# A change to a kernel

A Trainium2 kernel in Tile. Each change is traced through the code before it is run; then its result is given, and at the end why.

## The inputs

From the reference program:

~~~python
D_MODEL = 2048
BATCH = 1
SEQ = 256
DEPTH = 1
CHUNK = 64
H_A = 8
DK_A = 128
DV_A = 128
D_A = H_A * DK_A
H_B = 8
DH_B = 128
D_B = H_B * DH_B
N_PAST_CHUNKS = 8
BAND = N_PAST_CHUNKS + 1
REL_FUTURE = CHUNK - 1
REL_PAST = 2 * CHUNK - 1
N_REL = REL_FUTURE + REL_PAST + 1
D_FF = -(-8 * D_MODEL // (3 * 256)) * 256
N_IN = 4 * D_A + 3 * D_B + 2 * D_MODEL
EPS = 1e-6
kernel_name = "hybrid_hgrn2_chunkattn_gated_block"
_drawn_inputs = setup_inputs
def setup_inputs(seed: int = 0) -> dict:
    key = jax.random.key(seed)
    ks = jax.random.split(key, 16)
    f32 = jnp.float32
    def nrm(k, shape, scale):
        return jax.random.normal(k, shape, f32) * scale
    return {
        "x": nrm(ks[0], (BATCH, SEQ, D_MODEL), 1.0),
        "w_in": nrm(ks[1], (DEPTH, D_MODEL, N_IN), D_MODEL ** -0.5),
        "b_gate": nrm(ks[2], (DEPTH, 2 * D_MODEL), 0.02),
        "norm_mix": 1.0 + nrm(ks[3], (DEPTH, D_MODEL), 0.02),
        "norm_ffn": 1.0 + nrm(ks[4], (DEPTH, D_MODEL), 0.02),
        "hgrn_lb_logits": nrm(ks[5], (DEPTH + 1, D_A), 0.5),
        "hgrn_out_gain": 1.0 + nrm(ks[6], (DEPTH, D_A), 0.02),
        "q_gain": 1.0 + nrm(ks[7], (DEPTH, DH_B), 0.02),
        "k_gain": 1.0 + nrm(ks[8], (DEPTH, DH_B), 0.02),
        "rel_bias": nrm(ks[9], (DEPTH, H_B, N_REL), 0.1),
        "w_proj_a": nrm(ks[10], (DEPTH, D_A, D_MODEL), D_A ** -0.5),
        "w_proj_b": nrm(ks[11], (DEPTH, D_B, D_MODEL), D_B ** -0.5),
        "w_out": nrm(ks[12], (DEPTH, D_MODEL, D_MODEL), D_MODEL ** -0.5),
        "w_ffn_in": nrm(ks[13], (DEPTH, D_MODEL, 2 * D_FF), D_MODEL ** -0.5),
        "w_ffn_out": nrm(ks[14], (DEPTH, D_FF, D_MODEL), D_FF ** -0.5),
    }
def setup_inputs(seed=0):
    import zlib
    import numpy as np
    out = dict(_drawn_inputs(seed))
    spreads = {}
    factors = {'b_gate': 8.0,
     'norm_mix': 5.508,
     'norm_ffn': 16.623,
     'hgrn_lb_logits': 2.881,
     'hgrn_out_gain': 7.943,
     'q_gain': 8.0,
     'k_gain': 8.0,
     'rel_bias': 24.472}
    for name, (base, spread) in spreads.items():
        noise = np.random.default_rng([zlib.crc32(name.encode()), seed]).standard_normal(out[name].shape)
        drawn = base * np.exp(spread * noise) if base else spread * noise
        out[name] = __import__('jax').numpy.asarray(drawn.astype(out[name].dtype))
    for name, factor in factors.items():
        out[name] = (out[name] * factor).astype(out[name].dtype)
    return out
~~~

## The kernel

This version passes the check below.

~~~python
from contextlib import ExitStack
import numpy as np
import concourse.bass as bass
import concourse.tile as tile
from concourse import mybir
from concourse.masks import make_identity
from concourse._compat import with_exitstack
F32 = mybir.dt.float32
F32R = mybir.dt.float32r
U32 = mybir.dt.uint32
AF = mybir.ActivationFunctionType
ALU = mybir.AluOpType
AX = mybir.AxisListType
P = 128
T = 256
D = 2048
KD = D // P
DFF = 5632
NJ = DFF // 512
EPS = 1e-6
LEVELS = (64, 32, 16, 8, 4, 2, 1)
NEG = -1e30
LN_MIN = 2.0 ** -64
C_NM, C_NF, C_LB, C_OG, C_QG, C_KG = 0, 16, 32, 48, 56, 57
NPAR = 58
PREP_AHEAD = 500
N_WARM = 5
@with_exitstack
def block_kernel(ctx: ExitStack, tc: tile.TileContext, x, x_t, w_in, w_pa, w_pb, w_out, w_fi, w_fo,
                 params, b_gate, bias, masks, out):
    nc = tc.nc
    cpool = ctx.enter_context(tc.tile_pool(name="cpool", bufs=1))
    wraw_p = ctx.enter_context(tc.tile_pool(name="wraw", bufs=5))
    whi_p = ctx.enter_context(tc.tile_pool(name="whi", bufs=4))
    wlo_p = ctx.enter_context(tc.tile_pool(name="wlo", bufs=4))
    big = ctx.enter_context(tc.tile_pool(name="big", bufs=33))
    small = ctx.enter_context(tc.tile_pool(name="small", bufs=4))
    t2_p = ctx.enter_context(tc.tile_pool(name="t2", bufs=5))
    mm = ctx.enter_context(tc.tile_pool(name="mm", bufs=4, space=bass.MemoryType.PSUM))
    aux = ctx.enter_context(tc.tile_pool(name="aux", bufs=4, space=bass.MemoryType.PSUM))
    uid = [0]
    def nm(s):
        uid[0] += 1
        return f"{s}_{uid[0]}"
    def t4(shape, s, dt=F32):
        return big.tile(shape, dt, tag="t4", name=nm(s))
    def t_small(shape, s):
        return small.tile(shape, F32, tag=s, name=nm(s))
    def t2(shape, s):
        return t2_p.tile(shape, F32, tag="t2", name=nm(s))
    def bank(shape):
        return aux.tile(shape, F32, tag="bank", name=nm("bank"))
    ident = cpool.tile([P, P], F32, tag="ident", name="ident")
    make_identity(nc, ident)
    neg_half = cpool.tile([P, 8], F32, tag="neg_half", name="neg_half")
    nc.gpsimd.memset(neg_half, -0.5)
    nc.scalar.preload_act_table(AF.Exp)
    warm = cpool.tile([P, 512], F32, tag="warm", name="warm")
    nc.vector.memset(warm, 0.0)
    warm_ps = aux.tile([P, 512], F32, tag="bank", name="warm_ps")
    for _ in range(N_WARM):
        nc.tensor.matmul(warm_ps[:, 0:256], lhsT=warm[:, 0:P], rhs=warm[:, 0:256], start=True,
                         stop=True)
    def rsqrt_mean(dst, ss, n):
        w = ss.shape[-1]
        ms = t_small([P, 8], "ms")
        nc.vector.tensor_scalar(ms[:, :w], ss, 1.0 / n, EPS, ALU.mult, ALU.add)
        nc.gpsimd.tensor_tensor(out=dst, in0=ms[:, :w], in1=neg_half[:, :w], op=ALU.pow)
    running = []
    def tick():
        for g in list(running):
            if next(g, None) is None:
                running.remove(g)
    def start(g):
        running.append(g)
    def drain():
        while running:
            tick()
    first_block = [0]
    def fetch(w, nb, kc, n=4, pinned=False):
        raw = wraw_p.tile([P, 4, 512], F32, tag="raw", name=nm("raw"))
        for k in range(0, 4, n):
            sl = slice(k, k + n)
            d = nc.sync.dma_start(out=raw[:, sl, :], in_=w[nb, kc, :, sl, :])
            if pinned:
                tc.keep_in_program_order(d)
        return raw
    def load_weights(w, nb, kc, n=2, raw=None):
        raw = fetch(w, nb, kc) if raw is None else raw
        res = []
        for hf in range(2):
            src = raw[:, 2 * hf:2 * hf + 2, :]
            hi = whi_p.tile([P, 2, 512], F32R, tag="hi", name=nm("whi"))
            lo = wlo_p.tile([P, 2, 512], F32R, tag="lo", name=nm("wlo"))
            for k in range(0, 2, n):
                sl = slice(k, k + n)
                nc.scalar.copy(hi[:, sl, :], src[:, sl, :])
                nc.vector.tensor_tensor(out=lo[:, sl, :], in0=src[:, sl, :],
                                        in1=hi[:, sl, :].bitcast(F32), op=ALU.subtract)
            res += [(hi[:, 0, :], lo[:, 0, :]), (hi[:, 1, :], lo[:, 1, :])]
        return res
    def product(w, nb, n_chunks, act, prologue=None, last=False):
        ps = [mm.tile([P, 512], F32, tag="mm", name=nm("mm")) for _ in range(2)]
        for kc in range(n_chunks):
            if prologue is not None:
                ws = load_weights(w, nb, kc, 1 if kc < 2 else 2, prologue(kc))
            else:
                with tc.high_priority(offset=min(PREP_AHEAD, tc.cur_priority - first_block[0])):
                    ws = load_weights(w, nb, kc)
            order = [(k4, m) for k4 in range(4) for m in range(2)]
            if last and kc == n_chunks - 1:
                order = [(k4, m) for m in range(2) for k4 in range(4)]
            for n, (k4, m) in enumerate(order):
                wh, wl = ws[k4]
                ah, al = act(kc * 4 + k4, m)
                nc.tensor.matmul(ps[m], lhsT=ah, rhs=wh, start=kc == 0 and k4 == 0, stop=False)
                nc.tensor.matmul(ps[m], lhsT=ah, rhs=wl, start=False, stop=False)
                nc.tensor.matmul(ps[m], lhsT=al, rhs=wh, start=False,
                                 stop=kc == n_chunks - 1 and k4 == 3)
                if n % 4 == 3:
                    tick()
        return ps
    def split_tiles(s):
        return (t4([P, 4, T], s + "h", F32R), t4([P, 4, T], s + "l", F32R))
    def transpose_pair(nat, pair):
        pt = bank([P, 2, T])
        for j in range(2):
            c = (2 * pair + j) * P
            for m in range(2):
                nc.tensor.transpose(out=pt[:, j, m * P:(m + 1) * P], in_=nat[:, m, c:c + P],
                                    identity=ident)
        return pt
    def transpose_split_pair(nat, pair, hi, lo, gain=None):
        pt = transpose_pair(nat, pair)
        if gain is None:
            sl = slice(2 * pair, 2 * pair + 2)
            nc.scalar.copy(hi[:, sl, :], pt)
            nc.vector.tensor_tensor(out=lo[:, sl, :], in0=pt, in1=hi[:, sl, :].bitcast(F32),
                                    op=ALU.subtract)
            return
        for j in range(2):
            k = 2 * pair + j
            nc.scalar.activation(hi[:, k, :], pt[:, j, :], AF.Copy, scale=gain[:, k:k + 1])
            nc.vector.scalar_tensor_tensor(out=lo[:, k, :], in0=pt[:, j, :],
                                           scalar=gain[:, k:k + 1],
                                           in1=hi[:, k, :].bitcast(F32),
                                           op0=ALU.mult, op1=ALU.subtract)
    def transpose_split(nat, hi, lo, gain=None, wait=2):
        for _ in range(wait):
            yield 1
        for pair in range(2):
            transpose_split_pair(nat, pair, hi, lo, gain)
            yield 1
    def picker(tiles):
        def act(k, m):
            hi, lo = tiles[k // 4]
            return hi[:, k % 4, m * P:(m + 1) * P], lo[:, k % 4, m * P:(m + 1) * P]
        return act
    par = cpool.tile([P, NPAR], F32, tag="par", name="par")
    xs = []
    xT = []
    ss_x = cpool.tile([P, 2, 4], F32, tag="ss_x", name="ss_x")
    r1 = cpool.tile([P, 2], F32, tag="r1", name="r1")
    def sumsq_block(src, ss, c):
        for m in range(2):
            junk = t2([P, 512], "junk")
            nc.scalar.activation(junk, src[:, m, :], AF.Square, accum_out=ss[:, m, c:c + 1])
    def rstd_rows(ss, r):
        tot = t_small([P, 8], "tot")
        nc.vector.tensor_reduce(out=tot[:, 0:2], in_=ss, axis=AX.X, op=ALU.add)
        rsqrt_mean(r, tot[:, 0:2], D)
    x_v = x.rearrange("(m p) d -> p m d", p=P)
    def x_block(c):
        xt = t4([P, 4, T], "xt")
        with tc.high_priority():
            for i in range(0, 4, 2 if c == 0 else 4):
                sl = slice(i, i + (2 if c == 0 else 4))
                tc.keep_in_program_order(
                    nc.sync.dma_start(out=xt[:, sl, :], in_=x_t[c, :, sl, :]))
                if c == 0 and i == 0:
                    tc.keep_in_program_order(nc.sync.dma_start(out=par, in_=params))
            raw = fetch(w_in, 2, c, 1 if c < 2 else 2, pinned=True)
        hi, lo = split_tiles("xT")
        xT.append((hi, lo))
        for k in range(4):
            g = par[:, C_NM + 4 * c + k:C_NM + 4 * c + k + 1]
            nc.scalar.activation(hi[:, k, :], xt[:, k, :], AF.Copy, scale=g)
            nc.vector.scalar_tensor_tensor(out=lo[:, k, :], in0=xt[:, k, :], scalar=g,
                                           in1=hi[:, k, :].bitcast(F32), op0=ALU.mult,
                                           op1=ALU.subtract)
        if c == 3:
            with tc.high_priority():
                for i in range(4):
                    xn = t4([P, 2, 512], "x")
                    tc.keep_in_program_order(
                        nc.sync.dma_start(out=xn, in_=x_v[:, :, i * 512:(i + 1) * 512]))
                    xs.append(xn)
        return raw
    act_x = picker(xT)
    ps_f0 = product(w_in, 2, 4, act_x, prologue=x_block)
    first_block[0] = tc.cur_priority
    for c in range(4):
        sumsq_block(xs[c], ss_x, c)
    rstd_rows(ss_x, r1)
    msk = cpool.tile([P, len(LEVELS), 64], F32, tag="msk", name="msk")
    tc.keep_in_program_order(nc.sync.dma_start(out=msk, in_=masks))
    seg = t4([P, 4 * T], "seg")
    nc.gpsimd.memset(seg, 1.0)
    nc.gpsimd.memset(seg.rearrange("p (n l) -> p n l", l=64)[:, :, 0:1], 0.0)
    lbm = cpool.tile([P, 8], F32, tag="lbm", name="lbm")
    lbe = cpool.tile([P, 2, 8], F32, tag="lbe", name="lbe")
    one_m = cpool.tile([P, 8], F32, tag="one_m", name="one_m")
    lb_m1 = cpool.tile([P, 8], F32, tag="lb_m1", name="lb_m1")
    lb_c = cpool.tile([P, 8], F32, tag="lb_c", name="lb_c")
    l0, l1 = par[:, C_LB:C_LB + 8], par[:, C_LB + 8:C_LB + 16]
    nc.vector.tensor_tensor(out=lbm, in0=l0, in1=l1, op=ALU.max)
    nc.vector.tensor_tensor(out=lbe[:, 0, :], in0=l0, in1=lbm, op=ALU.subtract)
    nc.vector.tensor_tensor(out=lbe[:, 1, :], in0=l1, in1=lbm, op=ALU.subtract)
    nc.scalar.activation(lbe, lbe, AF.Exp)
    nc.vector.tensor_tensor(out=lbm, in0=lbe[:, 0, :], in1=lbe[:, 1, :], op=ALU.add)
    nc.vector.reciprocal(lbm, lbm)
    nc.vector.tensor_tensor(out=lb_c, in0=lbe[:, 0, :], in1=lbm, op=ALU.mult)
    nc.vector.tensor_scalar(lb_m1, lb_c, 1.0, -1.0, ALU.mult, ALU.add)
    nc.vector.tensor_scalar(one_m, lb_c, -1.0, 1.0, ALU.mult, ALU.add)
    nc.vector.tensor_scalar(lb_c, lb_c, LN_MIN, 0.0, ALU.max, ALU.add)
    qg = cpool.tile([P, 1], F32, tag="qg", name="qg")
    nc.vector.tensor_scalar(qg, par[:, C_QG:C_QG + 1], float(P) ** -0.5, 0.0, ALU.mult, ALU.add)
    kg = par[:, C_KG:C_KG + 1]
    def silu_nat(ps, s):
        nat = t4([P, 2, 512], s)
        for m in range(2):
            sg = t2([P, 512], "sig")
            nc.scalar.activation(sg, ps[m], AF.Sigmoid, scale=r1[:, m:m + 1])
            nc.vector.scalar_tensor_tensor(out=nat[:, m, :], in0=ps[m], scalar=r1[:, m:m + 1],
                                           in1=sg, op0=ALU.mult, op1=ALU.mult)
        return nat
    def scaled_nat(ps, s):
        nat = t4([P, 2, 512], s)
        for m in range(2):
            nc.scalar.activation(nat[:, m, :], ps[m], AF.Copy, scale=r1[:, m:m + 1])
        return nat
    def hgrn_forget(ps, half, b, kk):
        snat = t4([P, 2, 512], "snat")
        for m in range(2):
            nc.scalar.activation(snat[:, m, :], ps[m], AF.Sigmoid, scale=r1[:, m:m + 1])
        yield 1
        yield 1
        lf = t4([P, 4, T], "lf")
        for pair in range(2):
            pt = transpose_pair(snat, pair)
            for j in range(2):
                h = 2 * pair + j
                g = 4 * half + h
                nc.scalar.activation(lf[:, h, :], pt[:, j, :], AF.Ln, bias=lb_c[:, g:g + 1],
                                     scale=one_m[:, g:g + 1])
                nc.vector.tensor_scalar(kk[:, h, :], pt[:, j, :], lb_m1[:, g:g + 1],
                                        one_m[:, g:g + 1], ALU.mult, ALU.add)
            yield 1
        nc.vector.tensor_tensor_scan(out=b.rearrange("p h t -> p (h t)"), data0=seg,
                                     data1=lf.rearrange("p h t -> p (h t)"), initial=0.0,
                                     op0=ALU.mult, op1=ALU.add)
    def hgrn_query(ps, qT):
        qn = silu_nat(ps, "qn")
        yield 1
        yield 1
        for pair in range(2):
            pt = transpose_pair(qn, pair)
            nc.vector.tensor_copy(qT[:, 2 * pair:2 * pair + 2, :], pt)
            yield 1
    def level_factors(L, b, kk, qT):
        n = 512 // L
        def halves(ap):
            return ap.rearrange("p h t -> p (h t)").rearrange("p (n two l) -> p n two l",
                                                              two=2, l=L)
        e = t4([P, 4, T], "lev")
        ev, bv, kv, qv = halves(e), halves(b), halves(kk), halves(qT)
        ref = bv[:, :, 0, L - 1:L].to_broadcast([P, n, L])
        nc.vector.tensor_tensor(out=ev[:, :, 0, :], in0=ref, in1=bv[:, :, 0, :], op=ALU.subtract)
        far = None
        if L == 64:
            nc.gpsimd.tensor_copy(ev[:, :, 1, :], bv[:, :, 1, :])
            far = t4([P, 4, T], "far")
            e1 = b[:, :, 127:128].to_broadcast([P, 4, 64])
            e2 = b[:, :, 191:192].to_broadcast([P, 4, 64])
            nc.vector.tensor_tensor(out=far[:, :, 0:64], in0=e[:, :, 0:64], in1=e1, op=ALU.add)
            nc.vector.tensor_tensor(out=far[:, :, 64:128], in0=e1, in1=b[:, :, 64:128],
                                    op=ALU.subtract)
            nc.gpsimd.tensor_copy(far[:, :, 128:192], b[:, :, 128:192])
            nc.vector.tensor_tensor(out=far[:, :, 192:256], in0=b[:, :, 192:256], in1=e2,
                                    op=ALU.add)
            nc.scalar.activation(far, far, AF.Exp)
            nc.vector.tensor_tensor(out=far[:, :, 0:P], in0=far[:, :, 0:P], in1=kk[:, :, 0:P],
                                    op=ALU.mult)
            nc.vector.tensor_tensor(out=far[:, :, P:T], in0=far[:, :, P:T], in1=qT[:, :, P:T],
                                    op=ALU.mult)
        else:
            nc.vector.tensor_tensor(out=ev[:, :, 1, :], in0=bv[:, :, 1, :], in1=ref,
                                    op=ALU.subtract)
        nc.scalar.activation(e, e, AF.Exp)
        nc.vector.tensor_tensor(out=ev[:, :, 0, :], in0=ev[:, :, 0, :], in1=kv[:, :, 0, :],
                                op=ALU.mult)
        nc.vector.tensor_tensor(out=ev[:, :, 1, :], in0=ev[:, :, 1, :], in1=qv[:, :, 1, :],
                                op=ALU.mult)
        return e, far
    def level_scores(li, L, e, acc):
        pl = bank([P, 8, 64])
        for h in range(4):
            for i in range(2):
                xi = e[:, h, i * P:(i + 1) * P]
                nc.tensor.matmul(pl[:, 2 * h + i, :].rearrange("p (n l) -> p n l", l=L), lhsT=xi,
                                 rhs=xi.rearrange("p (n two l) -> p n two l", two=2,
                                                  l=L)[:, :, 1, :],
                                 start=True, stop=True)
        nc.vector.copy_predicated(
            out=acc.rearrange("p g (n two l) -> p g n two l", two=2, l=L)[:, :, :, 1, :],
            mask=msk[:, li, :].bitcast(U32).rearrange("p (n l) -> p n l", l=L)[
                :, None, :, :].to_broadcast([P, 8, 64 // L, L]),
            data=pl.rearrange("p g (n l) -> p g n l", l=L))
    def hgrn_mix(half, b, kk, qT, v, sg, hi, lo):
        gain = par[:, C_OG + 4 * half:C_OG + 4 * half + 4]
        acc = t4([P, 8, P], "acc")
        e, far = level_factors(LEVELS[0], b, kk, qT)
        for pair in range(2):
            pd = bank([P, 4, P])
            for j in range(4):
                h, i = 2 * pair + j // 2, j % 2
                nc.tensor.matmul(pd[:, j, :], lhsT=kk[:, h, i * P:(i + 1) * P],
                                 rhs=qT[:, h, i * P:(i + 1) * P], start=True, stop=True)
            nc.vector.tensor_tensor(out=acc[:, 4 * pair:4 * pair + 4, :], in0=pd,
                                    in1=ident[:, None, :].to_broadcast([P, 4, P]), op=ALU.mult)
            yield 1
        yield 1
        for li, L in enumerate(LEVELS):
            if li + 1 < len(LEVELS):
                nxt, _ = level_factors(LEVELS[li + 1], b, kk, qT)
            level_scores(li, L, e, acc)
            e = nxt
            yield 1
            yield 1
        sc = t2([P, 4, P], "sc")
        pf = bank([P, 4, P])
        for h in range(4):
            nc.tensor.matmul(pf[:, h, :], lhsT=far[:, h, 0:P], rhs=far[:, h, P:T], start=True,
                             stop=True)
        nc.scalar.copy(sc, pf)
        yield 1
        y = t4([P, 2, 512], "y")
        for i in range(2):
            po = bank([P, 4, P])
            for h in range(4):
                c = slice(h * P, (h + 1) * P)
                if i == 1:
                    nc.tensor.matmul(po[:, h, :], lhsT=sc[:, h, :], rhs=v[:, 0, c], start=True,
                                     stop=False)
                nc.tensor.matmul(po[:, h, :], lhsT=acc[:, 2 * h + i, :], rhs=v[:, i, c],
                                 start=i == 0, stop=True)
            ss = t_small([P, 8], "ss")
            junk = t2([P, 512], "junk")
            for h in range(4):
                nc.scalar.activation(junk[:, h * P:(h + 1) * P], po[:, h, :], AF.Square,
                                     accum_out=ss[:, h:h + 1])
            rs = t_small([P, 8], "rs")
            rsqrt_mean(rs[:, 0:4], ss[:, 0:4], P)
            for h in range(4):
                c = slice(h * P, (h + 1) * P)
                nc.vector.scalar_tensor_tensor(out=y[:, i, c], in0=po[:, h, :],
                                               scalar=rs[:, h:h + 1], in1=sg[:, i, c],
                                               op0=ALU.mult, op1=ALU.mult)
            yield 1
        yield from transpose_split(y, hi, lo, gain, wait=2)
    def head_norm_T(ps, gain, dst, s):
        nat = scaled_nat(ps, s)
        ss = t_small([P, 8], "ss")
        for m in range(2):
            junk = t2([P, 512], "junk")
            for h in range(4):
                c = slice(h * P, (h + 1) * P)
                nc.scalar.activation(junk[:, c], nat[:, m, c], AF.Square,
                                     accum_out=ss[:, 4 * m + h:4 * m + h + 1])
        rs = t_small([P, 8], "rs")
        rsqrt_mean(rs, ss, P)
        for m in range(2):
            v = nat[:, m, :].rearrange("p (h d) -> p h d", d=P)
            nc.vector.tensor_tensor(out=v, in0=v,
                                    in1=rs[:, 4 * m:4 * m + 4, None].to_broadcast([P, 4, P]),
                                    op=ALU.mult)
        for _ in range(4):
            yield 1
        for pair in range(2):
            pt = transpose_pair(nat, pair)
            nc.scalar.activation(dst[:, 2 * pair:2 * pair + 2, :], pt, AF.Copy, scale=gain)
            yield 1
    def attention(half, pair, qT, kT, v, yh, yl):
        g = 4 * half + 2 * pair
        bt = t4([P, 2, 3 * P], "bias")
        nc.sync.dma_start(out=bt, in_=bias[g // 2])
        nc.gpsimd.memset(bt.rearrange("p h (b s) -> p h b s", b=3)[0:64, :, 1:3, 64:P], NEG)
        s = t4([P, 2, 3 * P], "s")
        for j in range(2):
            h = 2 * pair + j
            pq = bank([P, 3 * P])
            nc.tensor.matmul(pq[:, 0:T], lhsT=qT[:, h, P:T], rhs=kT[:, h, :], start=True,
                             stop=True)
            nc.tensor.matmul(pq[:, T:T + P], lhsT=qT[:, h, 0:P], rhs=kT[:, h, 0:P],
                             start=True, stop=True)
            nc.vector.tensor_tensor(out=s[:, j, :], in0=pq, in1=bt[:, j, :], op=ALU.add)
        mx = t_small([P, 8], "mx")
        sm = t_small([P, 8], "sm")
        rc = t_small([P, 8], "rc")
        nc.vector.tensor_reduce(out=mx[:, 0:2], in_=s[:, :, 0:T], axis=AX.X, op=ALU.max,
                                negate=True)
        nc.vector.tensor_reduce(out=mx[:, 2:4], in_=s[:, :, T:3 * P], axis=AX.X, op=ALU.max,
                                negate=True)
        parts = [(c, j, slice(0, T) if c < 2 else slice(T, 3 * P))
                 for c, j in ((0, 0), (1, 1), (2, 0), (3, 1))]
        for c, j, sl in parts:
            nc.scalar.activation(s[:, j, sl], s[:, j, sl], AF.Exp, bias=mx[:, c:c + 1],
                                 accum_out=sm[:, c:c + 1])
        nc.vector.reciprocal(rc[:, 0:4], sm[:, 0:4])
        for c, j, sl in parts:
            nc.vector.tensor_scalar(s[:, j, sl], s[:, j, sl], rc[:, c:c + 1], 0.0, ALU.mult,
                                    ALU.add)
        for _ in range(4):
            yield 1
        pT = t4([P, 2, 3 * P], "pT")
        for j in range(2):
            pt = bank([P, 3 * P])
            for bi in range(3):
                c = slice(bi * P, (bi + 1) * P)
                nc.tensor.transpose(out=pt[:, c], in_=s[:, j, c], identity=ident)
            nc.scalar.copy(pT[:, j, :], pt)
        yield 1
        yield 1
        po = bank([P, 2, T])
        for j in range(2):
            h = 2 * pair + j
            cv = slice(h * P, (h + 1) * P)
            nc.tensor.matmul(po[:, j, 0:P], lhsT=v[:, 0, cv], rhs=pT[:, j, T:3 * P],
                             start=True, stop=True)
            nc.tensor.matmul(po[:, j, P:T], lhsT=v[:, 0, cv], rhs=pT[:, j, 0:P], start=True,
                             stop=False)
            nc.tensor.matmul(po[:, j, P:T], lhsT=v[:, 1, cv], rhs=pT[:, j, P:T], start=False,
                             stop=True)
        sl = slice(2 * pair, 2 * pair + 2)
        nc.scalar.copy(yh[:, sl, :], po)
        nc.vector.tensor_tensor(out=yl[:, sl, :], in0=po, in1=yh[:, sl, :].bitcast(F32),
                                op=ALU.subtract)
    def after(n, g):
        for _ in range(n):
            yield 1
        yield from g
    def begin(g):
        next(g)
        start(g)
    yaT, ybT = [], []
    for half in range(2):
        ps = ps_f0 if half == 0 else product(w_in, 2 + half, 4, act_x)
        b, kk, qT = (t4([P, 4, T], s) for s in ("b", "kk", "qT"))
        begin(hgrn_forget(ps, half, b, kk))
        begin(hgrn_query(product(w_in, 0 + half, 4, act_x), qT))
        v = scaled_nat(product(w_in, 4 + half, 4, act_x), "v")
        sg = silu_nat(product(w_in, 6 + half, 4, act_x), "sg")
        yaT.append(split_tiles("ya"))
        start(hgrn_mix(half, b, kk, qT, v, sg, *yaT[half]))
    for half in range(2):
        qT, kT = (t4([P, 4, T], s) for s in ("qbT", "kbT"))
        begin(head_norm_T(product(w_in, 8 + half, 4, act_x), qg, qT, "qb"))
        begin(head_norm_T(product(w_in, 10 + half, 4, act_x), kg, kT, "kb"))
        v = scaled_nat(product(w_in, 12 + half, 4, act_x), "vb")
        ybT.append(split_tiles("yb"))
        start(after(1, attention(half, 0, qT, kT, v, *ybT[half])))
        start(after(4, attention(half, 1, qT, kT, v, *ybT[half])))
    gates = {}
    for nb in range(4):
        for br in range(2):
            c = 4 * br + nb
            bg = t2([P, 512], "bg")
            nc.sync.dma_start(out=bg, in_=b_gate[c:c + 1, :].to_broadcast([P, 512]))
            ps = product(w_in, 14 + c, 4, act_x)
            gt = t4([P, 2, 512], "gate")
            for m in range(2):
                nc.vector.scalar_tensor_tensor(out=gt[:, m, :], in0=ps[m], scalar=r1[:, m:m + 1],
                                               in1=bg, op0=ALU.mult, op1=ALU.add)
                nc.scalar.activation(gt[:, m, :], gt[:, m, :], AF.Sigmoid)
            gates[br, nb] = gt
    act_a, act_b = picker(yaT), picker(ybT)
    mT = []
    for nb in range(4):
        ga, gb = gates[0, nb], gates[1, nb]
        ps = product(w_pa, nb, 2, act_a)
        for m in range(2):
            nc.vector.tensor_tensor(out=ga[:, m, :], in0=ps[m], in1=ga[:, m, :], op=ALU.mult)
        ps = product(w_pb, nb, 2, act_b)
        for m in range(2):
            nc.vector.tensor_tensor(out=gb[:, m, :], in0=ps[m], in1=gb[:, m, :], op=ALU.mult)
            nc.gpsimd.tensor_tensor(out=gb[:, m, :], in0=ga[:, m, :], in1=gb[:, m, :], op=ALU.add)
        mT.append(split_tiles("mT"))
        start(transpose_split(gb, *mT[nb]))
    act_m = picker(mT)
    x2T = []
    ss2 = cpool.tile([P, 2, 4], F32, tag="ss2", name="ss2")
    r2 = cpool.tile([P, 2], F32, tag="r2", name="r2")
    for nb in range(4):
        ps = product(w_out, nb, 4, act_m)
        for m in range(2):
            nc.vector.tensor_tensor(out=xs[nb][:, m, :], in0=ps[m], in1=xs[nb][:, m, :],
                                    op=ALU.add)
        x2T.append(split_tiles("x2T"))
        start(transpose_split(xs[nb], *x2T[nb], gain=par[:, C_NF + 4 * nb:C_NF + 4 * nb + 4]))
        sumsq_block(xs[nb], ss2, nb)
    rstd_rows(ss2, r2)
    act_x2 = picker(x2T)
    hT = []
    for j in range(NJ):
        ps = product(w_fi, j, 4, act_x2)
        hn = t4([P, 2, 512], "hn")
        for m in range(2):
            nc.scalar.activation(hn[:, m, :], ps[m], AF.Silu, scale=r2[:, m:m + 1])
        ps = product(w_fi, NJ + j, 4, act_x2)
        for m in range(2):
            nc.vector.scalar_tensor_tensor(out=hn[:, m, :], in0=ps[m], scalar=r2[:, m:m + 1],
                                           in1=hn[:, m, :], op0=ALU.mult, op1=ALU.mult)
        hT.append(split_tiles("hT"))
        start(transpose_split(hn, *hT[j]))
    act_h = picker(hT)
    out_v = out.rearrange("(m p) d -> p m d", p=P)
    for nb in range(4):
        ps = product(w_fo, nb, NJ, act_h, last=nb == 3)
        for m in range(2):
            pieces = 2 if nb == 3 and m == 1 else 1
            w = 512 // pieces
            for i in range(pieces):
                sl = slice(i * w, (i + 1) * w)
                nc.vector.tensor_tensor(out=xs[nb][:, m, sl], in0=ps[m][:, sl],
                                        in1=xs[nb][:, m, sl], op=ALU.add)
                nc.sync.dma_start(out=out_v[:, m, nb * 512 + i * w:nb * 512 + (i + 1) * w],
                                  in_=xs[nb][:, m, sl])
def _blocks(w):
    k, n = w.shape
    return np.ascontiguousarray(
        w.reshape(k // 512, 4, P, n // 512, 512).transpose(3, 0, 2, 1, 4))
def _level_masks():
    m = np.zeros((P, len(LEVELS), 64), np.float32)
    s = np.arange(P)[:, None]
    j = np.arange(64)[None, :]
    for i, L in enumerate(LEVELS):
        m[:, i, :] = (s // (2 * L) == j // L) & (s % (2 * L) < L)
    return m
def kernel(**inputs):
    import concourse.bacc as bacc
    from concourse.bass_utils import run_bass_kernel_spmd
    a = {k: np.asarray(v) for k, v in inputs.items()}
    cols = lambda v: v.reshape(-1, P).T
    params = np.concatenate(
        [cols(a["norm_mix"][0]), cols(a["norm_ffn"][0]), cols(a["hgrn_lb_logits"][0]),
         cols(a["hgrn_lb_logits"][1]), cols(a["hgrn_out_gain"][0]), cols(a["q_gain"][0]),
         cols(a["k_gain"][0])], axis=1)
    tq, ts = np.arange(P)[:, None], np.arange(P)[None, :]
    own = np.clip(tq - ts, -63, 127) + 63
    before = np.clip(tq - ts + P, -63, 127) + 63
    idx = np.concatenate([before, own, own], axis=1)
    bias = a["rel_bias"][0][:, idx].reshape(4, 2, P, 3 * P).transpose(0, 2, 1, 3)
    arrays = {
        "x": a["x"][0],
        "x_t": a["x"][0].T.reshape(4, 4, P, T).transpose(0, 2, 1, 3),
        "w_in": _blocks(a["w_in"][0]), "w_pa": _blocks(a["w_proj_a"][0]),
        "w_pb": _blocks(a["w_proj_b"][0]), "w_out": _blocks(a["w_out"][0]),
        "w_fi": _blocks(a["w_ffn_in"][0]), "w_fo": _blocks(a["w_ffn_out"][0]),
        "params": params, "b_gate": a["b_gate"][0].reshape(8, 512), "bias": bias,
        "masks": _level_masks(),
    }
    arrays = {f"in_{k}": np.ascontiguousarray(v) for k, v in arrays.items()}
    nc = bacc.Bacc("TRN2", target_bir_lowering=False, num_devices=1,
                   dynamic_dma_scratch_size=1024)
    args = []
    for k, v in arrays.items():
        ap = nc.dram_tensor(k, v.shape, mybir.dt.from_np(v.dtype), kind="ExternalInput").ap()
        if k.startswith("in_w_"):
            ap = ap.rearrange("n c p k f -> n c p k f")
        args.append(ap)
    args.append(nc.dram_tensor("out", (T, D), F32, kind="ExternalOutput").ap())
    with tile.TileContext(nc, schedule_with_timeline_sim=True) as tc:
        block_kernel(tc, *args)
    r = run_bass_kernel_spmd(nc, [arrays], core_ids=[0])
    return r.results[0]["out"].reshape(1, T, D)
~~~

## The check

Each version is built for the chip and then run in the instruction-level simulator with its race detector on. The run must end, and the outputs must be finite and agree with the reference within bounds. A version can fail by a data race, a semaphore race, a deadlock, NaN or inf, wrong values, a read of memory that it has not written, or a refusal by the build. The simulator fills memory that was never written with NaN and refuses most reads of bytes that still belong to an earlier tile. Tile gives a tile its slot at its first write; tiles of one tag take their slots in the order in which the code first writes them, while other ready work may be reordered; a deadlock over slots is found when the kernel is built.

## Change 1, to the kernel above

~~~diff
--- before.py
+++ after.py
@@ -18,7 +18,7 @@
 DFF = 5632
 NJ = DFF // 512
 EPS = 1e-6
-LEVELS = (64, 32, 16, 8, 4, 2, 1)
+LEVELS = (32, 8, 2)
 NEG = -1e30
 LN_MIN = 2.0 ** -64
 C_NM, C_NF, C_LB, C_OG, C_QG, C_KG = 0, 16, 32, 48, 56, 57
@@ -33,8 +33,9 @@
     wraw_p = ctx.enter_context(tc.tile_pool(name="wraw", bufs=5))
     whi_p = ctx.enter_context(tc.tile_pool(name="whi", bufs=4))
     wlo_p = ctx.enter_context(tc.tile_pool(name="wlo", bufs=4))
-    big = ctx.enter_context(tc.tile_pool(name="big", bufs=33))
+    big = ctx.enter_context(tc.tile_pool(name="big", bufs=30))
     small = ctx.enter_context(tc.tile_pool(name="small", bufs=4))
+    t6_p = ctx.enter_context(tc.tile_pool(name="t6", bufs=2))
     t2_p = ctx.enter_context(tc.tile_pool(name="t2", bufs=5))
     mm = ctx.enter_context(tc.tile_pool(name="mm", bufs=4, space=bass.MemoryType.PSUM))
     aux = ctx.enter_context(tc.tile_pool(name="aux", bufs=4, space=bass.MemoryType.PSUM))
@@ -48,6 +49,8 @@
         return small.tile(shape, F32, tag=s, name=nm(s))
     def t2(shape, s):
         return t2_p.tile(shape, F32, tag="t2", name=nm(s))
+    def t6(s):
+        return t6_p.tile([P, 8, 192], F32, tag="t6", name=nm(s))
     def bank(shape):
         return aux.tile(shape, F32, tag="bank", name=nm("bank"))
     ident = cpool.tile([P, P], F32, tag="ident", name="ident")
@@ -202,7 +205,7 @@
     for c in range(4):
         sumsq_block(xs[c], ss_x, c)
     rstd_rows(ss_x, r1)
-    msk = cpool.tile([P, len(LEVELS), 64], F32, tag="msk", name="msk")
+    msk = cpool.tile([P, len(LEVELS) + 1, 192], F32, tag="msk", name="msk")
     tc.keep_in_program_order(nc.sync.dma_start(out=msk, in_=masks))
     seg = t4([P, 4 * T], "seg")
     nc.gpsimd.memset(seg, 1.0)
@@ -267,74 +270,117 @@
             pt = transpose_pair(qn, pair)
             nc.vector.tensor_copy(qT[:, 2 * pair:2 * pair + 2, :], pt)
             yield 1
+    def far_factors(b, kk, qT):
+        far = t4([P, 4, T], "far")
+        e0, e1, e2 = (b[:, :, c:c + 1].to_broadcast([P, 4, 64]) for c in (63, 127, 191))
+        nc.vector.tensor_tensor(out=far[:, :, 0:64], in0=e0, in1=b[:, :, 0:64], op=ALU.subtract)
+        nc.vector.tensor_tensor(out=far[:, :, 0:64], in0=far[:, :, 0:64], in1=e1, op=ALU.add)
+        nc.vector.tensor_tensor(out=far[:, :, 64:128], in0=e1, in1=b[:, :, 64:128],
+                                op=ALU.subtract)
+        nc.gpsimd.tensor_copy(far[:, :, 128:192], b[:, :, 128:192])
+        nc.vector.tensor_tensor(out=far[:, :, 192:256], in0=b[:, :, 192:256], in1=e2, op=ALU.add)
+        nc.scalar.activation(far, far, AF.Exp)
+        nc.vector.tensor_tensor(out=far[:, :, 0:P], in0=far[:, :, 0:P], in1=kk[:, :, 0:P],
+                                op=ALU.mult)
+        nc.vector.tensor_tensor(out=far[:, :, P:T], in0=far[:, :, P:T], in1=qT[:, :, P:T],
+                                op=ALU.mult)
+        return far
+    def flat(ap):
+        return ap.rearrange("p h t -> p (h t)")
+    def parts(L):
+        n = 32 // L
+        off = 0
+        for i in range(3):
+            yield i, slice(off, off + n * (3 - i) * L)
+            off += n * (3 - i) * L
     def level_factors(L, b, kk, qT):
-        n = 512 // L
-        def halves(ap):
-            return ap.rearrange("p h t -> p (h t)").rearrange("p (n two l) -> p n two l",
-                                                              two=2, l=L)
-        e = t4([P, 4, T], "lev")
-        ev, bv, kv, qv = halves(e), halves(b), halves(kk), halves(qT)
-        ref = bv[:, :, 0, L - 1:L].to_broadcast([P, n, L])
-        nc.vector.tensor_tensor(out=ev[:, :, 0, :], in0=ref, in1=bv[:, :, 0, :], op=ALU.subtract)
-        far = None
-        if L == 64:
-            nc.gpsimd.tensor_copy(ev[:, :, 1, :], bv[:, :, 1, :])
-            far = t4([P, 4, T], "far")
-            e1 = b[:, :, 127:128].to_broadcast([P, 4, 64])
-            e2 = b[:, :, 191:192].to_broadcast([P, 4, 64])
-            nc.vector.tensor_tensor(out=far[:, :, 0:64], in0=e[:, :, 0:64], in1=e1, op=ALU.add)
-            nc.vector.tensor_tensor(out=far[:, :, 64:128], in0=e1, in1=b[:, :, 64:128],
+        n = 32 // L
+        ek = t4([P, 4, T], "ek")
+        eq = t6("eq")
+        kv, bk = (flat(z).rearrange("p (n l) -> p n l", l=L) for z in (ek, b))
+        nc.vector.tensor_tensor(out=kv, in0=bk[:, :, L - 1:L].to_broadcast([P, 1024 // L, L]),
+                                in1=bk, op=ALU.subtract)
+        bq, qq = (flat(z).rearrange("p (g n l) -> p g n l", g=8, l=4 * L) for z in (b, qT))
+        segs = []
+        for i, c in parts(L):
+            w = (3 - i) * L
+            ev = eq[:, :, c].rearrange("p g (n l) -> p g n l", l=w)
+            segs.append((ev, qq[:, :, :, (i + 1) * L:]))
+            if L == 32 and i == 1:
+                nc.gpsimd.tensor_copy(ev, bq[:, :, :, 2 * L:])
+                continue
+            ref = bq[:, :, :, (i + 1) * L - 1:(i + 1) * L].to_broadcast([P, 8, n, w])
+            nc.vector.tensor_tensor(out=ev, in0=bq[:, :, :, (i + 1) * L:], in1=ref,
                                     op=ALU.subtract)
-            nc.gpsimd.tensor_copy(far[:, :, 128:192], b[:, :, 128:192])
-            nc.vector.tensor_tensor(out=far[:, :, 192:256], in0=b[:, :, 192:256], in1=e2,
-                                    op=ALU.add)
-            nc.scalar.activation(far, far, AF.Exp)
-            nc.vector.tensor_tensor(out=far[:, :, 0:P], in0=far[:, :, 0:P], in1=kk[:, :, 0:P],
-                                    op=ALU.mult)
-            nc.vector.tensor_tensor(out=far[:, :, P:T], in0=far[:, :, P:T], in1=qT[:, :, P:T],
-                                    op=ALU.mult)
-        else:
-            nc.vector.tensor_tensor(out=ev[:, :, 1, :], in0=bv[:, :, 1, :], in1=ref,
-                                    op=ALU.subtract)
-        nc.scalar.activation(e, e, AF.Exp)
-        nc.vector.tensor_tensor(out=ev[:, :, 0, :], in0=ev[:, :, 0, :], in1=kv[:, :, 0, :],
-                                op=ALU.mult)
-        nc.vector.tensor_tensor(out=ev[:, :, 1, :], in0=ev[:, :, 1, :], in1=qv[:, :, 1, :],
-                                op=ALU.mult)
-        return e, far
-    def level_scores(li, L, e, acc):
-        pl = bank([P, 8, 64])
-        for h in range(4):
-            for i in range(2):
-                xi = e[:, h, i * P:(i + 1) * P]
-                nc.tensor.matmul(pl[:, 2 * h + i, :].rearrange("p (n l) -> p n l", l=L), lhsT=xi,
-                                 rhs=xi.rearrange("p (n two l) -> p n two l", two=2,
-                                                  l=L)[:, :, 1, :],
-                                 start=True, stop=True)
-        nc.vector.copy_predicated(
-            out=acc.rearrange("p g (n two l) -> p g n two l", two=2, l=L)[:, :, :, 1, :],
-            mask=msk[:, li, :].bitcast(U32).rearrange("p (n l) -> p n l", l=L)[
-                :, None, :, :].to_broadcast([P, 8, 64 // L, L]),
-            data=pl.rearrange("p g (n l) -> p g n l", l=L))
+            if L == 32 and i == 0:
+                ref = bq[:, :, 0, 63:64].to_broadcast([P, 8, 64])
+                nc.vector.tensor_tensor(out=eq[:, :, 32:96], in0=eq[:, :, 32:96], in1=ref,
+                                        op=ALU.add)
+        nc.scalar.activation(ek, ek, AF.Exp)
+        nc.scalar.activation(eq, eq, AF.Exp)
+        nc.vector.tensor_tensor(out=ek, in0=ek, in1=kk, op=ALU.mult)
+        for ev, qv in segs:
+            nc.vector.tensor_tensor(out=ev, in0=ev, in1=qv, op=ALU.mult)
+        return ek, eq
+    def level_scores(li, L, ek, eq, acc):
+        n = 32 // L
+        for pair in range(4):
+            pl = bank([P, 2, 192])
+            for j in range(2):
+                g = 2 * pair + j
+                nc.tensor.matmul(pl[:, j, :], lhsT=ek[:, g // 2, (g % 2) * P:(g % 2 + 1) * P],
+                                 rhs=eq[:, g, :], start=True, stop=True)
+            av = acc[:, 2 * pair:2 * pair + 2, :].rearrange("p g (n l) -> p g n l", l=4 * L)
+            for i, c in parts(L):
+                w = (3 - i) * L
+                nc.vector.copy_predicated(
+                    out=av[:, :, :, (i + 1) * L:],
+                    mask=msk[:, li, c].bitcast(U32).rearrange("p (n l) -> p n l", l=w)[
+                        :, None, :, :].to_broadcast([P, 2, n, w]),
+                    data=pl[:, :, c].rearrange("p g (n l) -> p g n l", l=w))
+            if pair % 2 == 1:
+                yield 1
+    def next_factors(b, qT):
+        eq = t6("eq1")
+        nc.gpsimd.tensor_copy(eq[:, :, 0:P], flat(qT).rearrange("p (g t) -> p g t", t=P))
+        bo, qo = (flat(z).rearrange("p (g n two) -> p g n two", g=8, two=2) for z in (b, qT))
+        up = eq[:, :, P:192]
+        nc.vector.tensor_tensor(out=up, in0=bo[:, :, :, 1], in1=bo[:, :, :, 0], op=ALU.subtract)
+        nc.scalar.activation(up, up, AF.Exp)
+        nc.vector.tensor_tensor(out=up, in0=up, in1=qo[:, :, :, 1], op=ALU.mult)
+        return eq
+    def next_scores(kk, eq, acc):
+        for pair in range(4):
+            pl = bank([P, 2, 192])
+            for j in range(2):
+                g = 2 * pair + j
+                nc.tensor.matmul(pl[:, j, :], lhsT=kk[:, g // 2, (g % 2) * P:(g % 2 + 1) * P],
+                                 rhs=eq[:, g, :], start=True, stop=True)
+            sl = slice(2 * pair, 2 * pair + 2)
+            nc.vector.tensor_tensor(out=acc[:, sl, :], in0=pl[:, :, 0:P],
+                                    in1=ident[:, None, :].to_broadcast([P, 2, P]), op=ALU.mult)
+            nc.vector.copy_predicated(
+                out=acc[:, sl, :].rearrange("p g (n two) -> p g n two", two=2)[:, :, :, 1],
+                mask=msk[:, len(LEVELS), 0:64].bitcast(U32)[:, None, :].to_broadcast([P, 2, 64]),
+                data=pl[:, :, P:192])
+            if pair % 2 == 1:
+                yield 1
     def hgrn_mix(half, b, kk, qT, v, sg, hi, lo):
         gain = par[:, C_OG + 4 * half:C_OG + 4 * half + 4]
         acc = t4([P, 8, P], "acc")
-        e, far = level_factors(LEVELS[0], b, kk, qT)
-        for pair in range(2):
-            pd = bank([P, 4, P])
-            for j in range(4):
-                h, i = 2 * pair + j // 2, j % 2
-                nc.tensor.matmul(pd[:, j, :], lhsT=kk[:, h, i * P:(i + 1) * P],
-                                 rhs=qT[:, h, i * P:(i + 1) * P], start=True, stop=True)
-            nc.vector.tensor_tensor(out=acc[:, 4 * pair:4 * pair + 4, :], in0=pd,
-                                    in1=ident[:, None, :].to_broadcast([P, 4, P]), op=ALU.mult)
-            yield 1
+        eq = next_factors(b, qT)
+        yield 1
+        yield 1
+        nxt = level_factors(LEVELS[0], b, kk, qT)
+        yield from next_scores(kk, eq, acc)
         yield 1
         for li, L in enumerate(LEVELS):
+            ek, eq = nxt
             if li + 1 < len(LEVELS):
-                nxt, _ = level_factors(LEVELS[li + 1], b, kk, qT)
-            level_scores(li, L, e, acc)
-            e = nxt
+                nxt = level_factors(LEVELS[li + 1], b, kk, qT)
+            else:
+                far = far_factors(b, kk, qT)
+            yield from level_scores(li, L, ek, eq, acc)
             yield 1
             yield 1
         sc = t2([P, 4, P], "sc")
@@ -540,11 +586,16 @@
     return np.ascontiguousarray(
         w.reshape(k // 512, 4, P, n // 512, 512).transpose(3, 0, 2, 1, 4))
 def _level_masks():
-    m = np.zeros((P, len(LEVELS), 64), np.float32)
+    m = np.zeros((P, len(LEVELS) + 1, 192), np.float32)
     s = np.arange(P)[:, None]
-    j = np.arange(64)[None, :]
-    for i, L in enumerate(LEVELS):
-        m[:, i, :] = (s // (2 * L) == j // L) & (s % (2 * L) < L)
+    for li, L in enumerate(LEVELS):
+        off = 0
+        for i in range(3):
+            w = (3 - i) * L
+            j = np.arange(32 // L * w)[None, :]
+            m[:, li, off:off + j.size] = (s // (4 * L) == j // w) & (s // L % 4 == i)
+            off += j.size
+    m[:, -1, 0:64] = s == 2 * np.arange(64)[None, :]
     return m
 def kernel(**inputs):
     import concourse.bacc as bacc
~~~

### Trace

1. The diff, hunk by hunk.
- `LEVELS = (32, 8, 2)`: three radix-4 levels.
- `big` 33 to 30 slots; new pool `t6`, `bufs=2`, tile `[P, 8, 192]` fp32.
- `msk` becomes `[P, 4, 192]`.
- `far_factors` is split off; `level_factors` writes `ek` (tag `t4`) and `eq` (tag `t6`); `level_scores`, `next_scores` use `bank([P, 2, 192])`; `next_factors` writes `eq1` (tag `t6`).
- `hgrn_mix`: new order, new yields.
- `_level_masks`: host masks for the new layout.

2. SBUF per partition. `big` loses 3 × 4096 = 12288 bytes and `t6` adds 2 × 6144 = 12288. `msk` grows from 1792 to 3072, so the net is +1280. Pools: wraw 40960, whi 16384, wlo 16384, big 122880, t6 12288, t2 10240, small 6 tags × 4 × 32 = 768; sum 219904. cpool: ident 512, warm 2048, msk 3072, par 256, lbe 64, nine or ten tiles of 32, about 6300. Total about 226200, plus scratch 1024 gives 227200 against 229376. It fits by about 2 KiB. PSUM: `pl` is 1536 bytes, inside one bank, with `start=True, stop=True` on disjoint columns.

3. Layout. For L=32, `parts` gives 0:96, 96:160, 160:192; for L=8, n=4, widths 24, 16, 8 give the same slices; for L=2, n=16, likewise. All 192 columns of `eq` are written before `activation(eq, eq, Exp)`. `eq1` gets 0:128 from the copy and 128:192 from `up`. Each pair's slice of `acc` is fully written by the `ident` product in `next_scores` before any `copy_predicated` on it. `gpsimd.tensor_copy` has SBUF operands only.

4. Values. `b` restarts every 64 tokens (`seg`). At L=32, i=0: keys 0..31, reference b[31]; queries 32..63 get b[t]−b[31]; queries 64..127 sit in `eq[:, :, 32:96]` and get +b[63]. For i=1: keys 32..63, reference b[63], queries carry b[t] alone, which is the copy. For i=2: keys 64..95, reference b[95], same chunk. L=8 and L=2 stay inside one chunk. Pairs (2n, 2n+1) come from `up` with mask `s == 2 * j`; the diagonal from `ident`. All final exponents are at most 0. `far_factors` reproduces b[63]−b[s]+b[127]. Masks select `s // (4L) == j // w` and sub-block i, matching `av[..., (i+1)*L:]`. The arithmetic holds.

5. Slots of `t6` within one mix: eq1 takes slot A, eq32 slot B, eq8 needs A (readers of eq1 already written in `next_scores`), eq2 needs B (readers in `level_scores(32)`, earlier). One mix alone closes.

6. Do two mixes overlap? A product of 4 chunks ticks at n=3 and n=7: 8 ticks. Mix 0 starts after its `sg` product; mix 1 starts four products later, after tick 32. Count mix 0:
- tick 1: `next_factors`; tick 2: yield.
- tick 3: factors(32), `next_scores` pairs 0-1; tick 4: pairs 2-3; tick 5: yield.
- tick 6: factors(8), scores(32) pairs 0-1; 7: pairs 2-3; 8, 9: yields.
- ticks 10-13: level 8; ticks 14-15: level 2 scores; 16, 17: yields.
- tick 18: `pf`; 19, 20: `y`; 21, 22: waits; 23, 24: transposes.
Mix 0 ends before tick 32, so `t6` sees no interleaving. Mix 1 ends at tick 24-25 after its start, long before `act_a`.

7. Are mix inputs written before tick 1? `hgrn_forget` needs 4 ticks for the scan, `hgrn_query` 3 to 4, with 16 or more ticks available. Mix 0 reads `b`, `kk`, `qT` of half 0 through its arguments. Closed by `begin(...)` ahead of the `v` and `sg` products.

8. Slots of `big`, now 30, from first write to last read. Standing: xT 8 (until the last gate product), xs 4 (until the end), 12 in all.
- Half 0: seg, b, kk, qT, v, sg, acc = 19; `ek` two at once, or ek and far, 21; half 1 meanwhile adds snat, lf, b, kk, qn, qT: at most 27. Under 30.
- Mix 1 with attention: 12 + ya0 2 + b, kk, qT, v, sg, acc 6 + ek 2 + qb, qbT, kb, kbT 4 = 26; y, ya1 come as b, kk, qT leave. Under 30.
- Attention half 0: 12 + ya 4 + qT, kT, v 3 + bt, s, pT up to 6 + yb 2 + next qb, qbT 2 = at most 29.

9. Gate phase. Standing: xT 8, xs 4, ya 4, yb0 2 = 18. Attention half 1 runs during the first two gate products: qT, kT, v, bt, s, pT, yb1, gate 0: 18+3+4 (bt leaves after the add)+2+1 = 28. After it the standing count is 20, and gates accumulate: 8 tiles. The 8th `gt` is first written from `ps[m]` of the last `w_in` product; count 28. Fits, and xT then leaves.

10. Projection: xs 4, ya 4, yb 4, gates 8, mT growing by 2 as ga, gb leave: about 22. `w_out`: xs 4, mT 8, x2T 8 = 20.

11. FFN phase, untouched by the diff but governed by `bufs`. Standing: xs 4 (`in1=xs[nb][:, m, sl]` in the last loop), x2T 8 (read by every `product(w_fi, ..., act_x2)`). `hT.append(split_tiles("hT"))` adds 2 per j, NJ = 11, and no hT leaves until `product(w_fo, 3, NJ, act_h)`. The transposes of hn_j run at ticks 3 and 4 of the next product.
- j=5 start: 12 + hn_4 + hT_0..4 10 = 23.
- j=9, first product: 12 + hT_0..7 16 = 28, hn_8 29, hT_8 hi 30, hT_8 lo 31.
Is the passing constant consistent? At j=10's first product: 12 + hn_9 + hT_0..9 20 = 33, exactly `bufs=33`; hn_10 takes hn_9's slot, and hT_10 waits only for x2T, whose readers end with product `NJ + 10`. The old value was tight, and 30 is three short.

12. Can reordering free a slot? Suppose the scheduler runs matmuls ahead. x2T leaves only after product (`w_fi`, 21). That product needs `mm` slots (4, two per product), which are freed by the writes of hn_j. So hn_0..hn_9 must have been written, each held as hn (1 slot) or as hT (2 slots). First writes on tag `t4` keep code order: hT_8 hi and lo come before hn_9, hT_9 before hn_10. With hT_0..7, xs, x2T, hn_8 and hT_8 hi filling 30, hT_8 lo has no slot. hn_8 leaves only after both transposes of pairs; pair 1's transposes can run into `aux` banks, releasing hn_8 and giving lo its slot: 12 + 18 = 30. Then hn_9 needs slot 31. xs wait on `w_fo`, hT wait on `w_fo`, x2T wait on products 10, 20 and 21; products 9 and 20 hold all four `mm` banks until hn_9 is written, so product 10 cannot start. The cycle is closed on every order.

13. Remaining: `copy_predicated` with four-dimensional views has the form `[P, 2, n, w]`, the same rank as the removed call; the three-dimensional strided output in `next_scores` names each element once. The Trainium skill does not say more on its operand shapes.

14. Weighing. Space fits narrowly, the new arithmetic and the `t6` rotation close, and no read precedes its write. The FFN loop needs 33 slots of tag `t4` (32 or so with best reordering) and `bufs=30` leaves hn_9 waiting on x2T, which waits on `mm` banks held for hn_9. That is certain on every schedule and is found at build. A refusal of a new operand while tracing would come earlier but no line shows one. The forecast is a deadlock over slots.

Verdict before the run: it deadlocks (chance of passing: 4 in 100).

### Result

The version deadlocked.

~~~text
DeadlockException: Deadlock detected!
Tile hn_1419_8299 (needed by I-8300, InstActivation from kernel.py::564) is waiting for a slot of tag 't4' of pool 'big' (bufs=30); all of that tag's slots are held by hTh_1001_5769, hTh_1050_6066, hTh_1099_6363, hTh_1148_6660, hTh_1197_6957, hTh_1246_7254, hTh_1295_7551, hTh_1344_7848, hTh_1393_8145, hTl_1002_5770, hTl_1051_6067, hTl_1100_6364, hTl_1149_6661, hTl_1198_6958, hTl_1247_7255, hTl_1296_7552, hTl_1345_7849, hTl_1394_8146, x2Th_864_4967, x2Th_892_5131, x2Th_920_5295, x2Th_948_5459, x2Tl_865_4968, x2Tl_893_5132, x2Tl_921_5296, x2Tl_949_5460, x_31_276, x_32_278, x_33_280, x_34_282.
Tile mm_1444_8444 (needed by I-8456, InstMatmult from kernel.py::119) is waiting for a slot of tag 'mm' of pool 'mm' (bufs=4); all of that tag's slots are held by mm_1395_8147, mm_1396_8148, mm_1420_8302, mm_1421_8303.
Tile whi_1459_8530 (needed by I-8532, InstTensorCopy from kernel.py::100) is waiting for a slot of tag 'hi' of pool 'whi' (bufs=4); all of that tag's slots are held by whi_1447_8448, whi_1449_8452, whi_1452_8482, whi_1454_8486.
Tile raw_1486_8703 (needed by I-8704, InstDMACopy from kernel.py::87) is waiting for a slot of tag 'raw' of pool 'wraw' (bufs=5); all of that tag's slots are held by raw_1458_8528, raw_1463_8562, raw_1471_8601, raw_1476_8635, raw_1481_8669.
If the tiles on a line above must be live at the same time, raise bufs= for their tag or give some of them another tag.
  line 633, in kernel: with tile.TileContext(nc, schedule_with_timeline_sim=True) as tc:
~~~

## Trying a fix

Steps 11 and 12 found it: `hn_1419` is hn_9, and the 30 `t4` holders are four `x`, eight `x2T` and eighteen `hT` tiles. The line is `bufs=30`. Restoring 33 overfills SBUF, so `hn` should use the two idle `t6` slots.

~~~diff
--- before.py
+++ after.py
@@ -560,5 +560,5 @@
     for j in range(NJ):
         ps = product(w_fi, j, 4, act_x2)
-        hn = t4([P, 2, 512], "hn")
+        hn = t6_p.tile([P, 2, 512], F32, tag="t6", name=nm("hn"))
         for m in range(2):
             nc.scalar.activation(hn[:, m, :], ps[m], AF.Silu, scale=r2[:, m:m + 1])
~~~

`hn` takes 4096 of a slot's 6144 bytes, so pool space is unchanged. Through hT_8, `t4` holds 12 + 18 = 30. hT_9 then waits for x2T, but hn_9 and hn_10 fit in `t6`, so products 10 and 21 can finish and release x2T. Four `aux` banks can hold both transposed tiles meanwhile. Remaining risks are the narrow SBUF margin and new-layout faults that the deadlock hid, though the arithmetic closes. Chance of passing: 88 in 100.

The patched version passed the check.

The run confirms that the FFN loop, otherwise unchanged, builds with `bufs=30` once `hn` leaves `t4`; the patched version was not run on a chip. The patch cures the fault for the check and keeps the change whole. It gives up an overlap: hT_9 has no `t4` slots until `x2T` is released, and at most two `hn` tiles can be live. The SBUF estimate remains the trace's, but the pools fit.

## Why change 1 failed

The rule comes in part from the description of the check: a `t4` slot is taken at the first write, and first writes keep code order; the tiles here hold it to their last read. `xs` and `hT` are last read in the `w_fo` loop, `x2T` by the last `w_fi` product, so none of the holders can leave while the `mm` slots wait for `hn` to be written.

In the passing kernel `bufs=33` protected these lines: the peak in code order is 12 + 20 + 1 = 33.

On a chip. The build stops while the instructions are being ordered, so no program exists and nothing reaches a chip.

The trace in hindsight. Steps 11 and 12 decided it, with "12 + 18 = 30. Then hn_9 needs slot 31".

Step 2 is false at "small 6 tags × 4 × 32 = 768": there are seven tags (`ms`, `tot`, `ss`, `rs`, `mx`, `sm`, `rc`), 896 bytes. The total rises by 128 bytes, and about 2 KiB of room remains.

Step 14's "32 or so with best reordering" was a guess, and step 11's "30 is three short" holds only for strict code order. By step 12's own argument, one more slot lets hn_9 be written and the last two products release `x2T`, so 31 likely suffices; not run. The patched version rests on the same argument, with the place for hn_9 in `t6`.

The patched version keeps the new scoring code, which settles step 13's operand doubt and step 4's arithmetic for this check.

To carry over. When a change lowers `bufs` of a tag shared across the whole kernel, count that tag's live tiles in every phase, the untouched ones included, above all in a loop that appends tiles read only after it ends. At the peak, check whether any holder's last reader can run without the tile that is waiting.
